# A change to a kernel

A Trainium2 kernel in raw Bass. Each change is traced through the code before it is run; then its result is given, and at the end why.

## The inputs

From the reference program:

~~~python
D_MODEL = 1024
BATCH = 1
SEQ = 256
DEPTH = 2
EPS = 1e-6
CONV_WIDTH = 4
LRU_WIDTH = D_MODEL // 2
LRU_BLOCKS = 8
LRU_BLOCK = LRU_WIDTH // LRU_BLOCKS
LRU_C = 8.0
ATT_HEAD_DIM = 64
ATT_Q_HEADS = (D_MODEL // 2) // ATT_HEAD_DIM
ATT_KV_HEADS = 2
ATT_GROUPS = ATT_Q_HEADS // ATT_KV_HEADS
ATT_Q_WIDTH = ATT_Q_HEADS * ATT_HEAD_DIM
ATT_KV_WIDTH = ATT_KV_HEADS * ATT_HEAD_DIM
WINDOW = 128
ROPE_THETA = 10000.0
EVEN_IN_COLS = 2 * LRU_WIDTH + ATT_Q_WIDTH + 2 * ATT_KV_WIDTH
EVEN_MIX_WIDTH = LRU_WIDTH + ATT_Q_WIDTH
D_FF_DENSE = 2816
GDN_HEADS = 8
GDN_HEAD_DIM = 128
GDN_WIDTH = GDN_HEADS * GDN_HEAD_DIM
GDN_CHUNK = 64
ODD_IN_COLS = 4 * GDN_WIDTH + 2 * GDN_HEADS
N_EXPERTS = 8
TOP_K = 2
D_FF_EXPERT = 3584
N_EVEN = (DEPTH + 1) // 2
N_ODD = DEPTH // 2
HEAD_DIM = 64
N_HEADS = D_MODEL // HEAD_DIM
HEADS_A = (N_HEADS * 3) // 8
HEADS_B = N_HEADS // 4
HEADS_C = N_HEADS - HEADS_A - HEADS_B
D_A = HEADS_A * HEAD_DIM
D_B = HEADS_B * HEAD_DIM
CONV_A_WIDTH = 31
def setup_inputs(seed=0):
    out = dict(first_inputs(seed))
    for name, value in second_inputs(seed + 1).items():
        if name != "x":
            out[name + "_2"] = value
    return out
def setup_inputs(seed=0):
    import zlib
    import numpy as np
    out = dict(_drawn_inputs(seed))
    spreads = {}
    factors = {'e_k_norm': 7.249}
    for name, (base, spread) in spreads.items():
        noise = np.random.default_rng([zlib.crc32(name.encode()), seed]).standard_normal(out[name].shape)
        drawn = base * np.exp(spread * noise) if base else spread * noise
        out[name] = jnp.asarray(drawn.astype(out[name].dtype))
    for name, factor in factors.items():
        out[name] = (out[name] * factor).astype(out[name].dtype)
    return out
~~~

## The kernel

This version passes the check below. Parts that the changes do not touch are left out, as marked.

~~~python
from contextlib import ExitStack
import numpy as np
# ... lines 3 to 8 stand in the diff
AX = mybir.AxisListType
P = 128
SEQ, D = 256, 1024
NT = SEQ // P
KT = D // P
HALF = 512
# ... lines 15 to 17 left out
LT = LRU // P
CONV = 4
HQ, HKV, DH = 8, 2, 64
HK = HQ + HKV
LRU_C = 8.0
NEG = -1e30
# ... lines 24 to 29 stand in the diff
FC = 512
NC = FE // FC
DA, DB, DC = 384, 256, 384
AT = DA // P
TAPS_A, TAPS_C = 31, 3
HB = 4
LAYERS2 = 2
def columns(items):
    at, where = 0, {}
    for name, width in items:
        where[name] = (at, at + width)
        at += width
    return where, at
# ... lines 43 to 46 left out
SMALL_COLS, SMALL_W = columns([
    ("g0", KT), ("g1", KT), ("g2", KT), ("g3", KT),
# ... lines 49 to 53 left out
SMALL2_COLS, SMALL2_W = columns([
    ("g0", KT), ("g1", KT), ("g2", KT), ("conv_a_w", AT * TAPS_A), ("conv_a_b", AT),
# ... lines 56 to 72 left out
def place(nc, ctx, w):
    m = Place()
    def sb(name, width, dt=F32):
        return ctx.enter_context(nc.sbuf_tensor(name, [P, width], dt))
    def cut(t, at, *dims):
        n = 1
        for d in dims:
            n *= d
        ap = t[:, at:at + n]
        if len(dims) == 2:
            return ap.rearrange("p (a b) -> p a b", b=dims[1])
        if len(dims) == 3:
            return ap.rearrange("p (a b c) -> p a b c", b=dims[1], c=dims[2])
        return ap
    m.w = w
    m.sig = Signals(nc, ctx)
    m.ps = [ctx.enter_context(nc.psum_tensor(f"bank{i}", [P, HALF], F32)) for i in range(8)]
    m.mslot = [sb(f"mslot{i}", KT * HALF) for i in range(4)]
    m.res = cut(sb("res", NT * D), 0, NT, D)
    m.xn = cut(sb("xn", NT * D), 0, NT, D)
    m.xT = cut(sb("xT", KT * SEQ), 0, KT, SEQ)
    consts = sb("consts", CONST_W)
    small = sb("small", SMALL_W)
    small2 = sb("small2", LAYERS2 * SMALL2_W)
    m.consts, m.small, m.small2 = consts, small, small2
    m.c = {n: consts[:, a:b] for n, (a, b) in CONST_COLS.items()}
    m.s = {n: small[:, a:b] for n, (a, b) in SMALL_COLS.items()}
    m.s2 = [{n: small2[:, l * SMALL2_W + a:l * SMALL2_W + b] for n, (a, b) in SMALL2_COLS.items()}
            for l in range(LAYERS2)]
    stats = sb("stats", 32)
    m.ss, m.ms, m.sd, m.rstd = stats[:, 0:2], stats[:, 2:4], stats[:, 4:6], stats[:, 6:8]
    tiny = sb("tiny", 400)
# ... lines 105 to 117 stand in the diff
    e_in, e_out, o_in, o_out = w["e_w_in"][0], w["e_w_out"][0], w["o_w_in"][0], w["o_w_out"][0]
    out = [cols(e_in, 0, 512), cols(e_in, 512, 1024), cols(e_in, 1024, 1536), cols(e_in, 1536, 1792)]
    out += [cols(e_out, 0, 512), cols(e_out, 512, 1024)]
    out += [cols(o_in, 512 * i, 512 * i + 512) for i in range(8)]
    out += [cols(o_out, 0, 512), cols(o_out, 512, 1024)]
    for l in range(LAYERS2):
        w_in, w_out, at = w["w_in_2"][l], w["w_out_2"][l], 0
        for width in (DA, DA, 2 * DB, DC, DC, DC):
            out.append(cols(w_in, at, at + width))
            at += width
        out += [cols(w_out, 0, 512), cols(w_out, 512, 1024)]
    return out
B_EVEN, B_ODD, B_SECOND = 0, 6, 16
# ... lines 131 to 134 left out
    if i >= 4:
        block_used(sp, m, i - 4)
    if i >= B_SECOND and i < B_SECOND + 4:
        sp.wait_ge(m.sig["r_end"], 1)
    sp.dma_start(mblock(m, i), m.blocks[i][0]).then_inc(m.sig[f"m_in{i % 4}"], 16)
def block_used(eng, m, i):
# ... lines 141 to 169 stand in the diff
        dve.wait_ge(s["small_in"], 16)
    else:
        dve.drain()
    dve.tensor_tensor_reduce(m.xn[:, 0, :], m.res[:, 0, :], m.res[:, 0, :], 1.0, 0.0, ALU.mult, ALU.add,
                             m.ss[:, 0:1])
    dve.drain()
    dve.wait_ge(s["n_ss"], u + 1)
    dve.tensor_scalar(m.ms, m.ss, 1.0 / D, EPS, ALU.mult, ALU.add).then_inc(s["n_ms"], 1)
    dve.wait_ge(s["n_std"], u + 1)
    dve.reciprocal(m.rstd, m.sd).then_inc(s["n_rstd"], 1)
# ... lines 180 to 192 stand in the diff
        act.wait_ge(s["small_in"], 16)
    else:
        act.wait_ge(s["res_ready"], u)
    act.activation(m.xn[:, 1, :], m.res[:, 1, :], ACT.Square, accum_out=m.ss[:, 1:2]).then_inc(s["n_ss"], 1)
    act.wait_ge(s["n_ms"], u + 1)
    act.activation(m.sd, m.ms, ACT.Sqrt).then_inc(s["n_std"], 1)
# ... lines 199 to 204 stand in the diff
        for k in (2 * b, 2 * b + 1):
            act.activation(m.xT[:, k, :], m.ps[b][:, (k % 2) * SEQ:(k % 2 + 1) * SEQ], ACT.Copy,
                           scale=gain[:, k:k + 1]).then_inc(s["n_xT_a"], 1)
def norm_pe(pe, m, u):
    s = m.sig
    if u == 0:
        pe.wait_ge(s["const_in"], 16)
    pe.wait_ge(s["n_xn_d"], u + 1)
    pe.wait_ge(s["n_xn_a"], u + 1)
    for b in range(4):
        for k in (2 * b, 2 * b + 1):
            for t in range(NT):
# ... lines 217 to 224 stand in the diff
        block_in(pe, m, i + half)
        for t in range(NT):
            for k in range(KT):
                last = pe.matmul(m.ps[4 + 2 * t + half][:, :], yT[:, k, t * P:(t + 1) * P],
                                 mblock(m, i + half)[:, k, :], start=(k == 0), stop=(k == KT - 1))
            if t == NT - 1:
                last.then_inc(s[f"m_used{(i + half) % 4}"], 1)
            else:
                last.then_inc(s["o_done"], 1)
def out_dve(dve, m, i, n, scale=1.0):
    s = m.sig
    for half in range(2):
        for t in range(NT):
            if t == NT - 1:
                block_used(dve, m, i + half)
            else:
                dve.wait_ge(s["o_done"], 2 * n + half + 1)
            r = m.res[:, t, half * HALF:(half + 1) * HALF]
            last = dve.tensor_tensor(r, m.ps[4 + 2 * t + half][:, :], r, ALU.add)
# ... lines 244 to 274 stand in the diff
    gate(1)
    down(0, first=True)
    up(1)
    with pe.Fori(2, NU) as u:
        gate(u)
# ... lines 280 to 303 stand in the diff
            r = m.res[:, t, half * HALF:(half + 1) * HALF]
            last = dve.scalar_tensor_tensor(r, m.ps[4 + 2 * t + half][:, :], scale, r, ALU.mult, ALU.add)
    last.then_inc(s["res_ready"], 1)
def softplus_head(dve, x, neg, mag):
    dve.tensor_scalar(neg, x, -1.0, None, ALU.mult)
    dve.drain()
# ... lines 310 to 330 left out
def steps(names):
    value, seen = {}, []
    for i, name in enumerate(names.split()):
        seen.append(name)
# ... lines 335 to 338 left out
def even_mem(m):
    e = Place()
    e.xc, e.gl, e.rg, e.gi = (m.scr(i * 1024, LT, SEQ) for i in range(4))
    e.aa, e.th, e.hh = (m.scr(i * 1024, LT, SEQ) for i in range(4, 7))
# ... lines 343 to 355 left out
    e.pT1 = m.xT.rearrange("p k t -> p (k t)").rearrange("p (n h q) -> p n h q", n=2, h=HQ)
# ... lines 357 to 360 left out
def even_pe(pe, m):
    s, e, c = m.sig, even_mem(m), m.c
    for i, bank in ((0, 0), (1, 2)):
        block_in(pe, m, i)
        for j in range(LT):
            for k in range(KT):
                last = pe.matmul(m.ps[bank + j // 2][:, (j % 2) * SEQ:(j % 2 + 1) * SEQ],
                                 mblock(m, i)[:, k, j * P:(j + 1) * P], m.xT[:, k, :],
                                 start=(k == 0), stop=(k == KT - 1))
        last.then_inc(s[f"m_used{i}"], 1)
    for i in (2, 3):
        block_in(pe, m, i)
        width = m.blocks[i][1]
        for t in range(NT):
            for k in range(KT):
                last = pe.matmul(m.ps[2 * i + t][:, 0:width], m.xT[:, k, t * P:(t + 1) * P],
# ... lines 377 to 380 left out
    for bank, name, done in ((0, "w_a", "e_r"), (2, "w_i", "e_i")):
        for j in range(LT):
            last = pe.matmul(m.ps[bank + j // 2][:, (j % 2) * SEQ:(j % 2 + 1) * SEQ],
                             m.s[name][:, j * P:(j + 1) * P], e.xc[:, j, :], start=True, stop=True)
        last.then_inc(s[done], 1)
# ... lines 386 to 394 left out
    def score(n, h, bank, at):
        rows = slice((h % 2) * DH, (h % 2 + 1) * DH)
        return pe.matmul(m.ps[bank][:, at:at + (n + 1) * P], e.qT[rows, h // 2, n * P:(n + 1) * P],
                         e.kT[rows, h // (HQ // HKV), 0:(n + 1) * P], start=True, stop=True)
    for h in range(HQ):
        last = score(0, h, 4 + h % 2, (h // 2) * P)
    last.then_inc(s["e_sc"], 1)
    for h in range(4):
        last = score(1, h, 6 + h % 2, (h // 2) * 2 * P)
# ... lines 404 to 406 left out
        last = score(1, h, 4 + h % 2, (h // 2 - 2) * 2 * P)
# ... lines 408 to 410 left out
        last = pe.transpose(m.ps[4 + h // 4][:, (h % 4) * P:(h % 4 + 1) * P], e.p0[:, h, :], c["ident"])
        if h % 4 == 3:
            last.then_inc(s["e_pT"], 1)
    for n in range(2):
        for h in range(HQ):
            bank = (6, 7, 0, 1)[2 * n + h // 4]
            last = pe.transpose(m.ps[bank][:, (h % 4) * P:(h % 4 + 1) * P], e.p1[:, h, n * P:(n + 1) * P], c["ident"])
# ... lines 418 to 433 left out
def even_act(act, m):
    s, e = m.sig, even_mem(m)
    act.wait_ge(s["e_dve"], E_DVE["lamabs", 1])
    act.activation(e.lexp, e.lmag, ACT.Exp, scale=-1.0).then_inc(s["e_act"], 1)
# ... lines 438 to 443 left out
    for bank, out, bias, wait in ((0, e.rg, "b_a", "e_r"), (2, e.gi, "b_i", "e_i")):
        act.wait_ge(s[wait], 1)
        for j in range(LT):
            act.activation(out[:, j, :], m.ps[bank + j // 2][:, (j % 2) * SEQ:(j % 2 + 1) * SEQ], ACT.Sigmoid,
                           bias=m.s[bias][:, j:j + 1]).then_inc(s["e_act"], 1)
    act.wait_ge(s["e_qkT"], 1)
    for t in range(NT):
        act.activation(e.qT[:, :, t * P:(t + 1) * P], m.ps[4 + t][:, :].rearrange("p (a t) -> p a t", a=4),
                       ACT.Copy).then_inc(s["e_act"], 1)
    act.wait_ge(s["e_dve"], E_DVE["L", 1])
    act.activation(e.aa, e.rg, ACT.Exp).then_inc(s["e_act"], 1)
    act.activation(e.th, e.rg, ACT.Tanh, scale=-1.0).then_inc(s["e_act"], 1)
    act.wait_ge(s["e_dve"], E_DVE["u2", 1])
    act.activation(e.th, e.hh, ACT.Sqrt).then_inc(s["e_act"], 1)
# ... lines 458 to 465 left out
    for i, bank in ((1, 4), (3, 6), (5, 0)):
        act.wait_ge(s["e_pT"], i)
        out = e.pT0[:, 0:4, :] if i == 1 else e.pT1[:, i // 4, 0:4, :]
        act.activation(out, m.ps[bank][:, :].rearrange("p (a t) -> p a t", a=4), ACT.Copy).then_inc(s["e_act"], 1)
    act.wait_ge(s["e_o"], 1)
    act.activation(e.yT[:, LT:KT, 0:P], m.ps[2][:, :].rearrange("p (a t) -> p a t", a=4),
                   ACT.Copy).then_inc(s["e_act"], 1)
def even_dve(dve, m):
# ... lines 474 to 494 left out
    for t in range(NT):
        dve.tensor_copy(e.q10[:, t, 0:HALF], m.ps[4 + t][:, :])
        dve.tensor_copy(e.q10[:, t, HALF:HK * DH], m.ps[6 + t][:, 0:P])
# ... lines 498 to 512 left out
    for t in range(NT):
# ... lines 514 to 516 left out
        for a, op in ((0, ALU.subtract), (1, ALU.add)):
# ... lines 518 to 522 left out
        k = e.qr[:, t, HALF:HK * DH].rearrange("p (h d) -> p h d", h=HKV)
        last = dve.tensor_copy(e.kd[:, t].rearrange("p h (a d) -> p h a d", a=2), bc(k, 2, 2))
# ... lines 525 to 536 left out
    for half in range(2):
        dve.wait_ge(s["e_sc"], 2 + half)
        for b in range(2):
            bank = (6, 4)[half] + b
            dve.scalar_tensor_tensor(p1[:, b, 2 * half:2 * half + 2], m.ps[bank][:, :].rearrange("p (a k) -> p a k", a=2),
# ... lines 542 to 548 left out
    dve.tensor_tensor(e.es, sm["sinks"], e.mx, ALU.subtract)
# ... lines 550 to 552 left out
    dve.tensor_tensor(e.hh, e.aa, e.aa, ALU.mult)
    dve.tensor_tensor(e.gi, e.gi, e.xc, ALU.mult)
    dve.drain()
    dve.scalar_tensor_tensor(e.hh, e.hh, 1.0, e.th, ALU.add, ALU.mult).then_inc(s["e_dve"], 1)
# ... lines 557 to 559 left out
    for j in range(LT):
        dve.tensor_tensor_scan(e.hh[:, j, :], e.aa[:, j, :], e.gi[:, j, :], 0.0, ALU.mult, ALU.add)
    dve.drain()
    dve.tensor_tensor(e.yT[:, 0:LT, :], e.hh, e.gl, ALU.mult).then_inc(s["e_dve"], 1)
# ... lines 564 to 571 left out
    for i, bank in ((2, 5), (4, 7), (6, 1)):
        dve.wait_ge(s["e_pT"], i)
        out = e.pT0[:, 4:8, :] if i == 2 else e.pT1[:, i // 2 - 2, 4:8, :]
        dve.tensor_copy(out, m.ps[bank][:, :].rearrange("p (a t) -> p a t", a=4)).then_inc(s["e_dve"], 1)
# ... lines 576 to 578 left out
def odd_mem(m):
# ... lines 580 to 583 left out
    o.K, o.BK, o.Q, o.QD, o.BGK, o.BV, o.KD, o.knT, o.bkT, o.qnT, o.qdT, o.dec, o.gb, o.TT, o.S = buf[:15]
# ... lines 585 to 587 left out
    o.sg = m.xT.rearrange("p k t -> p (k t)").rearrange("p (t d) -> p t d", t=NT)
    names = "x neg mag ex z z2 p sp ea eb beta g eG ekd ss sd r oss osd orr".split()
    o.v = {n: m.tiny(16 * i, 16) for i, n in enumerate(names)}
# ... lines 591 to 593 left out
def heads4(bank):
    return bank[:, :].rearrange("p (h e) -> p h e", h=4)
def odd_pe(pe, m):
    s, o, c = m.sig, odd_mem(m), m.c
    w_ab = m.s["w_ab"].rearrange("p (k n) -> p k n", k=KT)
    for t in range(NT):
        for k in range(KT):
            last = pe.matmul(m.ps[0][:, t * 16:(t + 1) * 16], m.xT[:, k, t * P:(t + 1) * P], w_ab[:, k, :],
                             start=(k == 0), stop=(k == KT - 1))
    last.then_inc(s["d_ab"], 1)
    for b in range(6):
# ... lines 605 to 608 left out
        for j in range(4):
            for k in range(KT):
                last = pe.matmul(m.ps[2 + 2 * (b % 2) + j // 2][:, (j % 2) * SEQ:(j % 2 + 1) * SEQ],
                                 mblock(m, i)[:, k, j * P:(j + 1) * P], m.xT[:, k, :],
# ... lines 613 to 619 left out
    for half in range(2):
        i = B_ODD + 6 + half
        block_in(pe, m, i)
        for t in range(NT):
            for k in range(KT):
                last = pe.matmul(m.ps[((6, 7), (0, 1))[half][t]][:, :], m.xT[:, k, t * P:(t + 1) * P],
                                 mblock(m, i)[:, k, :], start=(k == 0), stop=(k == KT - 1))
        last.then_inc(s[f"m_used{i % 4}"], 1)
    for t in range(NT):
# ... lines 629 to 641 left out
        for part, bank in ((0, 4), (1, 6), (2, 0)):
            for h in range(GH):
                last = pe.transpose(m.ps[bank + h // 4][:, (h % 4) * P:(h % 4 + 1) * P],
# ... lines 645 to 648 left out
        if t == 1:
            pe.wait_ge(s["d_pool"], 2)
            back.append((o.QD, 2))
        for src, bank in back:
            for h in range(GH):
                last = pe.transpose(m.ps[bank + h // 4][:, (h % 4) * P:(h % 4 + 1) * P], src[:, h, :], c["ident"])
# ... lines 655 to 657 left out
        for rhs, bank in ((o.bkT, 4), (o.qnT, 6)):
            for h in range(GH):
                last = pe.matmul(m.ps[bank + h // 4][:, (h % 4) * P:(h % 4 + 1) * P], o.knT[:, h, :], rhs[:, h, :],
# ... lines 661 to 667 left out
        for k in range(1, NLEV):
# ... lines 669 to 679 left out
            for g in range(2):
                pe.wait_ge(s["d_Yc"], n + g + 1)
                for h in range(4 * g, 4 * g + 4):
                    cols = slice((h % 4) * P, (h % 4 + 1) * P)
                    if k < NLEV - 1:
                        pe.matmul(m.ps[2 + g][:, cols], o.TT[:, h, :], o.Y[:, h, :], start=True, stop=True)
                    last = pe.matmul(m.ps[4 + g][:, cols], o.Y[:, h, :], o.TT[:, h, :], start=True, stop=True)
# ... lines 687 to 705 left out
        for h in range(GH):
            cols = slice((h % 4) * P, (h % 4 + 1) * P)
            if t == 1:
                pe.matmul(m.ps[2 + h // 4][:, cols], o.qdT[:, h, :], o.S[:, h, :], start=True, stop=False)
            last = pe.matmul(m.ps[2 + h // 4][:, cols], o.AT[:, h, :], o.U[:, h, :], start=(t == 0), stop=True)
# ... lines 711 to 725 left out
def odd_pool(pool, m):
    s, o, v = m.sig, odd_mem(m), odd_mem(m).v
    for t in range(NT):
        pool.wait_ge(s["d_tok"], t + 1)
        pool.wait_ge(s["d_eG"], 1)
        th = slice(t * GH, (t + 1) * GH)
# ... lines 732 to 743 left out
def odd_norm_act(act, m, o, t):
    act.wait_ge(m.sig["d_oss"], t + 1)
    th = slice(t * GH, (t + 1) * GH)
    act.activation(o.v["osd"][:, th], o.v["oss"][:, th], ACT.Sqrt).then_inc(m.sig["d_osd"], 1)
def odd_act(act, m):
    s, o, v = m.sig, odd_mem(m), odd_mem(m).v
    act.wait_ge(s["d_gabs"], 1)
    act.activation(v["ex"], v["mag"], ACT.Exp, scale=-1.0)
    act.activation(v["ea"], m.s["a_log"], ACT.Exp)
    act.activation(v["eb"].rearrange("p (t h) -> p t h", t=NT), o.ab.rearrange("p (t n) -> p t n", t=NT)[:, :, GH:16],
                   ACT.Exp, scale=-1.0)
# ... lines 755 to 759 left out
    for half in range(2):
        block_used(act, m, B_ODD + 6 + half)
    for half in range(2):
        for t in range(NT):
            act.activation(o.sg[:, t, half * HALF:(half + 1) * HALF], m.ps[((6, 7), (0, 1))[half][t]][:, :], ACT.Silu)
# ... lines 765 to 769 left out
    for t in range(NT):
# ... lines 771 to 773 left out
        for g in range(2):
            act.activation(o.Q[:, 4 * g:4 * g + 4, :], heads4(m.ps[4 + g]), ACT.Copy).then_inc(s["d_Qa"], 1)
        act.wait_ge(s["d_ms"], t + 1)
        act.activation(v["sd"], v["ss"], ACT.Sqrt).then_inc(s["d_sd"], 1)
        for i, (out, bank) in enumerate(((o.knT, 4), (o.qnT, 0))):
            act.wait_ge(s["d_tr2"], 3 * t + 1 + 2 * i)
            for g in range(2):
                last = act.activation(out[:, 4 * g:4 * g + 4, :], heads4(m.ps[bank + g]), ACT.Copy)
            last.then_inc(s["d_tr2a"], 1)
        for g in range(2):
            act.wait_ge(s["d_T0p"], 2 * t + g + 1)
            act.activation(o.T[:, 4 * g:4 * g + 4, :], heads4(m.ps[g]), ACT.Copy).then_inc(s["d_T0a"], 1)
        for k in range(1, NLEV):
            n = 2 * ((NLEV - 1) * t + k - 1)
            for g in range(2):
                act.wait_ge(s["d_Y"], n + g + 1)
                act.activation(o.Y[:, 4 * g:4 * g + 4, :], heads4(m.ps[g]), ACT.Copy).then_inc(s["d_Yc"], 1)
# ... lines 791 to 793 left out
        for g in range(2):
            last = act.activation(o.U[:, 4 * g:4 * g + 4, :], heads4(m.ps[g]), ACT.Copy)
        last.then_inc(s["d_Ua"], 1)
        if t == 1:
            act.wait_ge(s["d_W"], 1)
            for g in range(2):
                last = act.activation(o.WT[:, 4 * g:4 * g + 4, :], heads4(m.ps[6 + g]), ACT.Copy)
            last.then_inc(s["d_Wa"], 1)
        act.wait_ge(s["d_O"], t + 1)
        for g in range(2):
            last = act.activation(o.o[:, t, 4 * g:4 * g + 4, :], heads4(m.ps[2 + g]), ACT.Copy)
        last.then_inc(s["d_oev"], 1)
        if t == 0:
            act.wait_ge(s["d_S"], 1)
            for g in range(2):
                last = act.activation(o.S[:, 4 * g:4 * g + 4, :], heads4(m.ps[4 + g]), ACT.Copy)
            last.then_inc(s["d_Sa"], 1)
    odd_norm_act(act, m, o, 1)
    for t in range(NT):
        act.wait_ge(s["d_otr"], t + 1)
        act.activation(o.yT[:, 0:4, t * P:(t + 1) * P], heads4(m.ps[4 * (1 - t)]), ACT.Copy).then_inc(s["d_ota"], 1)
def odd_dve(dve, m):
# ... lines 816 to 833 left out
    for b in range(6):
# ... lines 835 to 846 left out
        if b == 3:
# ... lines 848 to 850 left out
            dve.tensor_tensor(o.G[:, 16:32], o.G[:, 16:32], o.G[:, 0:16], ALU.subtract).then_inc(s["d_Gs"], 1)
            dve.tensor_copy(o.gb, bc(th("g", 0), 2, P)).then_inc(s["d_gb"], 1)
    for t in range(NT):
# ... lines 854 to 893 left out
        for i, (out, bank) in enumerate(((o.LT, 4), (o.AT, 6))):
# ... lines 895 to 897 left out
            for g in range(2):
                last = dve.tensor_tensor(out[:, 4 * g:4 * g + 4, :], heads4(m.ps[bank + g]),
# ... lines 900 to 905 left out
        dve.tensor_tensor(o.TT, bc(c["ident"], 1, GH), o.TT, ALU.subtract).then_inc(s["d_T0"], 1)
        for k in range(1, NLEV):
            n = 2 * ((NLEV - 1) * t + k - 1)
            for g in range(2):
                dve.wait_ge(s["d_Z"], n + g + 1)
                hs = slice(4 * g, 4 * g + 4)
                if k < NLEV - 1:
                    dve.tensor_tensor(o.T[:, hs, :], o.T[:, hs, :], heads4(m.ps[2 + g]), ALU.subtract)
                dve.tensor_tensor(o.TT[:, hs, :], o.TT[:, hs, :], heads4(m.ps[4 + g]), ALU.subtract)
# ... lines 915 to 921 left out
        else:
            dve.wait_ge(s["d_WS"], 1)
            dve.wait_ge(s["d_Ua"], 2)
            for g in range(2):
                hs = slice(4 * g, 4 * g + 4)
                last = dve.tensor_tensor(o.U[:, hs, :], o.U[:, hs, :], heads4(m.ps[4 + g]), ALU.subtract)
# ... lines 928 to 933 left out
def odd_norm_dve(dve, m, o, t):
    s, x = m.sig, o.o[:, t]
    th = slice(t * GH, (t + 1) * GH)
# ... lines 937 to 950 left out
def moe_mem(m):
# ... lines 952 to 956 left out
    r.silu = m.scr(1792, FC)
    r.h = m.scr(2304, FC)
    r.hT = m.scr(2816, FC // P, P)
    r.y = m.scr(3328, D)
# ... lines 961 to 963 left out
    at = [0]
    def tiny(n):
        at[0] += n
        return m.tiny(at[0] - n, n)
    te = lambda ap: ap.rearrange("p (t e) -> p t e", t=NT)
    r.lg, r.eq, r.sel1, r.sel2, r.sel, r.lg2, r.gate, r.rk1 = (te(tiny(NT * NE)) for _ in range(8))
# ... lines 970 to 974 left out
def moe_load(sp, m):
# ... lines 976 to 979 left out
    def gate_up(q, e, c):
        sp.wait_ge(s["r_gdone"], q * NC + c + 1)
        sp.dma_start(r.wg, wg[bass.ds(e, 1), :, :, bass.ds(c * FC, FC)].rearrange("e p k f -> p (e k) f")).then_inc(s["r_gin"], 16)
        sp.wait_ge(s["r_udone"], q * NC + c + 1)
        sp.dma_start(r.wu, wu[bass.ds(e, 1), :, :, bass.ds(c * FC, FC)].rearrange("e p k f -> p (e k) f")).then_inc(s["r_uin"], 16)
    def down(q, e, c, slot, used):
        sp.wait_ge(s["r_ddone"], used)
        sp.dma_start(r.wd[slot], wd[bass.ds(e, 1), :, bass.ds(c * (FC // P), FC // P), :]
                     .rearrange("e p k n -> p (e k) n")).then_inc(s[f"r_din{slot}"], 16)
    def expert(q, e):
        gate_up(q, e, 0)
        gate_up(q, e, 1)
        down(q, e, 0, 0, q * NC + 1)
        gate_up(q, e, 2)
        down(q, e, 1, 1, q * NC + 1)
        with sp.Fori(1, 3) as j:
            gate_up(q, e, 2 * j + 1)
            down(q, e, 2 * j, 0, q * NC + 2 * j)
            gate_up(q, e, 2 * j + 2)
            down(q, e, 2 * j + 1, 1, q * NC + 2 * j + 1)
        down(q, e, NC - 1, 0, q * NC + NC - 1)
    sp.wait_ge(s["r_q"], 1)
    rounds = sp.value_load(m.q_int[0:1, 1:2], min_val=1, max_val=2)
    with sp.Fori(0, rounds) as n:
        with sp.Fori(0, NE) as e:
            expert(n * NE + e, e)
def moe_steps(eng, m):
    eng.wait_ge(m.sig["r_q"], 1)
    return eng.value_load(m.q_int[0:1, 0:1], min_val=NE, max_val=2 * NE)
def moe_pe(pe, m):
    s, r, c = m.sig, moe_mem(m), m.c
    router = m.s["router"].rearrange("p (k e) -> p k e", k=KT)
    for t in range(NT):
        for k in range(KT):
            last = pe.matmul(m.ps[0][:, t * NE:(t + 1) * NE], m.xT[:, k, t * P:(t + 1) * P], router[:, k, :],
# ... lines 1015 to 1032 left out
    def inner(bank, w, arrived, done, i):
        pe.wait_ge(s[arrived], i * 16 + 16)
        for k in range(KT):
            last = pe.matmul(m.ps[bank][:, :], r.xgT[:, k, :], w[:, k, :], start=(k == 0), stop=(k == KT - 1))
        last.then_inc(s[done], 1)
# ... lines 1038 to 1042 left out
    def down(i, slot, uses, first=False, final=False):
        pe.wait_ge(s["r_hTd"], i + 1)
        pe.wait_ge(s[f"r_din{slot}"], uses * 16)
        for k in range(FC // P):
            for half in range(2):
                last = pe.matmul(m.ps[3 + half][:, :], r.hT[:, k, :], r.wd[slot][:, k, half * HALF:(half + 1) * HALF],
                                 start=first and k == 0, stop=final and k == FC // P - 1)
        last.then_inc(s["r_ddone"], 1)
    def chunk(i, slot, uses, first=False):
        pe.wait_ge(s["r_silu"], i)
        inner(0, r.wg, "r_gin", "r_gdone", i)
        turn(i - 1)
        inner(1, r.wu, "r_uin", "r_udone", i)
        down(i - 1, slot, uses, first=first)
    gather(0)
    with pe.Fori(0, steps) as q:
# ... lines 1059 to 1061 left out
        inner(0, r.wg, "r_gin", "r_gdone", i)
        inner(1, r.wu, "r_uin", "r_udone", i)
# ... lines 1064 to 1067 left out
        chunk(i + 1, 0, q * 4 + 1, first=True)
        chunk(i + 2, 1, q * 3 + 1)
        with pe.Fori(1, 3) as j:
# ... lines 1071 to 1073 left out
        down(i + NC - 1, 0, q * 4 + 4, final=True)
# ... lines 1075 to 1078 left out
        for t in range(NT):
            for half in range(2):
                pe.matmul(m.ps[(5, 6, 7, 2)[2 * t + half]][:, :], r.ohT[:, t * P:(t + 1) * P],
                          r.y[:, half * HALF:(half + 1) * HALF], start=True, stop=True).then_inc(s["r_scat"], 1)
    pe.drain().then_inc(s["r_end"], 1)
def moe_act(act, m):
# ... lines 1085 to 1088 left out
    def gathered(n):
        act.wait_ge(s["r_gath"], n + 1)
        for k in range(4):
            last = act.activation(r.xgT[:, k, :], m.ps[0][:, k * P:(k + 1) * P], ACT.Copy, scale=m.s["g3"][:, k:k + 1])
        last.then_inc(s["r_xga"], 1)
    def silu(i):
        act.wait_ge(s["r_gdone"], i + 2)
        act.wait_ge(s["r_h"], i + 1)
        act.activation(r.silu, m.ps[0][:, :], ACT.Silu).then_inc(s["r_silu"], 1)
    gathered(0)
    with act.Fori(0, steps) as q:
        silu(q * NC)
        act.wait_ge(s["r_ohT"], q + 1)
        act.activation(r.ohT, m.ps[7][:, 0:SEQ], ACT.Copy).then_inc(s["r_ohTa"], 1)
        with act.Fori(1, NC) as c:
            silu(q * NC + c)
        act.wait_ge(s["r_ddone"], q * NC + NC + 1)
        act.activation(r.y[:, 0:HALF], m.ps[3][:, :], ACT.Copy).then_inc(s["r_ya"], 1)
        gathered(q + 1)
def moe_dve(dve, m):
# ... lines 1109 to 1128 left out
    dve.tensor_tensor(r.ex, r.m2, r.m1, ALU.subtract).then_inc(s["r_e"], 1)
# ... lines 1130 to 1139 left out
    dve.tensor_tensor(r.gate, r.sel1, r.sel2, ALU.add)
# ... lines 1141 to 1145 left out
    for n in range(2):
        cols = slice(n * NE, (n + 1) * NE)
        dve.tensor_scalar(r.rank[:, :, cols], r.rk1, -1.0 - n * P, None, ALU.add)
        dve.tensor_copy(r.gates[:, :, cols], r.gate)
# ... lines 1150 to 1158 left out
    def one_hot(n):
        for t in range(NT):
            rank, gate = r.rank[:, t, bass.ds(n, 1)], r.gates[:, t, bass.ds(n, 1)]
            dve.tensor_scalar(r.oh[:, t, :], c["iota"], rank, None, ALU.is_equal)
            dve.tensor_scalar(r.ohg[:, t, :], c["iota"], rank, gate, ALU.is_equal, ALU.mult)
# ... lines 1164 to 1170 left out
    def hidden(i):
        dve.wait_ge(s["r_udone"], i + 2)
        dve.wait_ge(s["r_silu"], i + 1)
        dve.tensor_tensor(r.h, r.silu, m.ps[1][:, :], ALU.mult).then_inc(s["r_h"], 1)
    def turned(i):
        dve.wait_ge(s["r_hT"], i + 1)
        dve.tensor_copy(r.hT, m.ps[2][:, :].rearrange("p (j t) -> p j t", j=FC // P)).then_inc(s["r_hTd"], 1)
# ... lines 1178 to 1180 left out
    with dve.Fori(0, steps) as q:
        hidden(q * NC)
        with dve.Fori(1, NC) as ch:
            turned(q * NC + ch - 1)
            hidden(q * NC + ch)
# ... lines 1186 to 1189 left out
        dve.tensor_copy(r.y[:, HALF:D], m.ps[4][:, :]).then_inc(s["r_yd"], 1)
        gathered(q + 1)
        for t in range(NT):
            for half in range(2):
                dve.wait_ge(s["r_scat"], q * 4 + 2 * t + half + 1)
                x = m.res[:, t, half * HALF:(half + 1) * HALF]
                last = dve.tensor_tensor(x, x, m.ps[(5, 6, 7, 2)[2 * t + half]][:, :], ALU.add)
# ... lines 1197 to 1199 left out
def second_mem(m):
# ... lines 1201 to 1208 left out
    c.xh = m.scr(8080, NT, DA)
# ... lines 1210 to 1217 left out
def two_banks(m, bank, x, i):
    if i == 0:
        return m.ps[bank][:, :].rearrange("p (a t) -> p a t", a=2), x[:, 0:2, :]
    return m.ps[bank + 1][:, 0:SEQ], x[:, 2, :]
def second_pe(pe, m, l):
    s, c, base = m.sig, second_mem(m), B_SECOND + 8 * l
    def project(j, bank):
        block_in(pe, m, base + j)
        for a in range(AT):
            for k in range(KT):
                last = pe.matmul(m.ps[bank + a // 2][:, (a % 2) * SEQ:(a % 2 + 1) * SEQ],
                                 mblock(m, base + j)[:, k, a * P:(a + 1) * P], m.xT[:, k, :],
# ... lines 1230 to 1234 left out
    for t in range(NT):
        for k in range(KT):
            last = pe.matmul(m.ps[4 + t][:, :], m.xT[:, k, t * P:(t + 1) * P], mblock(m, base + 2)[:, k, :],
# ... lines 1238 to 1244 left out
    for t in range(NT):
        for h in range(HB):
            at = t * DB + h * 64
            last = pe.matmul(m.ps[4][:, at:at + 64], c.ws[:, h, :], c.v[:, t, h * 64:(h + 1) * 64],
# ... lines 1249 to 1251 left out
    for j in range(DB // P):
        for t in range(NT):
            at = j * SEQ + t * P
            last = pe.transpose(m.ps[5][:, at:at + P], c.y[:, t, j * P:(j + 1) * P], m.c["ident"])
# ... lines 1256 to 1262 left out
    for t in range(NT):
        pe.wait_ge(s["c_xh"], 2 * l + t + 1)
        for a in range(AT):
            last = pe.transpose(m.ps[2 + t][:, a * P:(a + 1) * P], c.xh[:, t, a * P:(a + 1) * P], m.c["ident"])
# ... lines 1267 to 1271 left out
def second_act(act, m, l):
# ... lines 1273 to 1276 left out
        last = act.activation(dst, src, ACT.Sigmoid)
# ... lines 1278 to 1280 left out
        last = act.activation(c.g[:, t, :], m.ps[4 + t][:, :], ACT.Gelu_apprx_tanh)
    last.then_inc(s["c_gb"], 1)
    for j, bank, out in ((3, 6, c.cbs), (4, 0, c.ccs), (5, 2, c.cxs)):
        block_used(act, m, base + j)
        for i in range(2):
            src, dst = two_banks(m, bank, out, i)
            last = act.activation(dst, src, ACT.Copy)
# ... lines 1288 to 1292 left out
    act.activation(c.mixT[:, AT:AT + 2, :], m.ps[5][:, :].rearrange("p (j t) -> p j t", j=2),
                   ACT.Copy).then_inc(s["c_ybT"], 1)
    act.wait_ge(s["c_ms"], 2 * l + 2)
    act.activation(c.sd[:, 2:4], c.var[:, 2:4], ACT.Sqrt).then_inc(s["c_sd"], 1)
    for t in range(NT):
        act.wait_ge(s["c_tr2"], 2 * l + t + 1)
        for a in range(AT):
            last = act.activation(c.mixT[:, a, t * P:(t + 1) * P], m.ps[2 + t][:, a * P:(a + 1) * P], ACT.Silu,
                                  scale=p["ln_a_g"][:, a:a + 1], bias=p["ln_a_b"][:, a:a + 1])
    last.then_inc(s["c_ya"], 1)
def second_dve(dve, m, l):
# ... lines 1304 to 1346 left out
    for t in range(NT):
        dve.tensor_scalar(c.xh[:, t, :], m.ps[t][:, 0:DA], c.mv[2 + t][:, 0:1], c.r[:, 2 + t:3 + t],
                          ALU.subtract, ALU.mult).then_inc(s["c_xh"], 1)
# ... lines 1350 to 1361 left out
def second_gate_scale(dve, m, c, l, p):
# ... lines 1363 to 1365 left out
    for t in range(NT):
        dve.tensor_scalar(c.v[:, t, :], c.g[:, t, DB:2 * DB], c.mv[t][:, 0:1], c.r[:, t:t + 1],
                          ALU.subtract, ALU.mult)
# ... lines 1369 to 1384 left out
            pool.tensor_tensor(c.zacc, c.zacc, c.zt, ALU.add)
            pool.drain()
    pool.tensor_tensor(c.mixT[:, AT + 2:KT, :], c.zacc, c.cbs, ALU.mult).then_inc(s["c_yc"], 1)
NAMES = [
    "x", "e_w_in", "e_w_out", "e_ffn_w_gate", "e_ffn_w_up", "e_ffn_w_down", "o_w_in", "o_w_out",
    "o_moe_w_gate", "o_moe_w_up", "o_moe_w_down", "ffn1_w_gate_2", "ffn1_w_up_2", "ffn1_w_down_2",
# ... lines 1391 to 1396 stand in the diff
        m.blocks = mix_blocks(w)
        s = m.sig
        gain2 = [[m.s2[l][f"g{i}"] for i in range(3)] for l in range(LAYERS2)]
        block = ctx.enter_context(nc.Block())
        @block.sync
        def _(sp):
# ... lines 1403 to 1420 left out
            if STAGES >= 5:
                for l in range(LAYERS2):
                    first = B_SECOND + 8 * l
                    def ahead(first=first):
                        for i in range(first, first + 4):
                            load_block(sp, m, i)
                    ffn_load(sp, m, 1 + 2 * l, w["ffn1_w_gate_2"][l], w["ffn1_w_up_2"][l], w["ffn1_w_down_2"][l], ahead)
                    for i in range(first + 4, first + 8):
# ... lines 1429 to 1432 left out
                sp.dma_start(final_gain(m), w["final"]).then_inc(s["final_in"], 16)
# ... lines 1434 to 1457 left out
                    norm_pe(pe, m, 5 + 3 * l)
                    second_pe(pe, m, l)
                    norm_pe(pe, m, 6 + 3 * l)
                    ffn_pe(pe, m, 2 + 2 * l)
        @block.scalar
        def _(act):
# ... lines 1464 to 1470 stand in the diff
                odd_act(act, m)
            if STAGES >= 4:
                norm_act(act, m, 3, m.s["g3"])
# ... lines 1474 to 1484 stand in the diff
        def _(dve):
# ... lines 1486 to 1492 stand in the diff
                odd_dve(dve, m)
            if STAGES >= 4:
                norm_dve(dve, m, 3, m.s["g3"])
                moe_dve(dve, m)
# ... lines 1497 to 1507 stand in the diff
                dve.wait_ge(s["n_xn_a"], 11)
                for t in range(NT):
                    last = dve.tensor_tensor(m.xn[:, t, :], m.xn[:, t, :], final_gain(m), ALU.mult)
                dve.drain().then_inc(s["out_ready"], 1)
        @block.gpsimd
        def _(pool):
# ... lines 1514 to 1518 left out
def final_gain(m):
    return m.xT.rearrange("p k t -> p (k t)")[:, 0:D]
def constants():
    i = np.arange(P)
    f = np.float32
    half = DH // 2
    inv = (f(10000.0) ** (-np.arange(half, dtype=f) / f(half))).astype(f)
    ang = np.arange(SEQ, dtype=f)[:, None] * inv[None, :]
    turn = lambda a: a.astype(f).reshape(NT, P, half).transpose(1, 0, 2).reshape(P, NT * half)
    level = []
    for k in range(NLEV):
        level.append((((i[None, :] >> k) & 1) == 1) & ((i[:, None] >> k) == (i[None, :] >> k) - 1))
    q, k = i[:, None] + P, np.arange(2 * P)[None, :]
    parts = {
# ... lines 1533 to 1543 left out
    return np.concatenate([parts[n] for n in CONST_COLS], 1).astype(f)
# ... lines 1545 to 1550 left out
def block_diagonal(a):
    out = np.zeros((P, LT, P), a.dtype)
    for h in range(a.shape[0]):
        r = slice((h % 2) * 64, (h % 2 + 1) * 64)
        out[r, h // 2, r] = a[h]
    return out.reshape(P, LT * P)
def kernel(**inputs):
# ... lines 1558 to 1560 left out
    parts = {
        "g0": by_partition(a["ln_mix"][0]), "g1": by_partition(a["ln_ffn"][0]),
# ... lines 1563 to 1575 left out
    small = np.concatenate([parts[n] for n in SMALL_COLS], 1)
    small2 = []
    for l in range(LAYERS2):
        parts = {
            "g0": by_partition(a["ffn1_norm_2"][l]), "g1": by_partition(a["mix_norm_2"][l]),
# ... lines 1581 to 1587 left out
        small2.append(np.concatenate([parts[n] for n in SMALL2_COLS], 1))
# ... lines 1589 to 1591 left out
    arrays["final"] = np.ascontiguousarray(rows(a["final_norm_2"]))
    arrays["consts"] = np.ascontiguousarray(constants())
    nc = bacc.Bacc("TRN2", target_bir_lowering=False, num_devices=1)
    w = {n: nc.dram_tensor(f"in_{n}", v.shape, F32, kind="ExternalInput").ap() for n, v in arrays.items()}
    out = nc.dram_tensor("out_x", (1, SEQ, D), F32, kind="ExternalOutput").ap()
# ... lines 1597 to 1599 left out
~~~

## The check

Each version is built for the chip and then run in the instruction-level simulator with its race detector on. The run must end, and the outputs must be finite and agree with the reference within bounds. A version can fail by a data race, a semaphore race, a deadlock, NaN or inf, wrong values, a read of memory that it has not written, or a refusal by the build. The simulator fills memory that was never written with NaN and refuses most reads of bytes that still belong to an earlier tile.

## Change 1, to the kernel above

~~~diff
--- before.py
+++ after.py
@@ -3,6 +3,7 @@
 import concourse.bass as bass
 from concourse import mybir
 F32 = mybir.dt.float32
+F32R = mybir.dt.float32r
 I32 = mybir.dt.int32
 ALU = mybir.AluOpType
 ACT = mybir.ActivationFunctionType
@@ -24,6 +25,7 @@
 DFF = 2816
 FU = 256
 NU = DFF // FU
+PIECE = KT * FU
 GH = 8
 NLEV = 7
 NE, FE = 8, 3584
@@ -105,13 +107,20 @@
     m.tiny = lambda i, n: tiny[:, i:i + n]
     m.q_int = sb("q_int", 2, I32)
     R = 23600
-    scratch = sb("scratch", R)
-    m.scr = lambda at, *dims: cut(scratch, at, *dims)
-    f0 = R - 3 * KT * FU
-    m.fslot = [cut(scratch, f0 + i * KT * FU, KT, FU) for i in range(2)]
-    m.fslot.append(cut(scratch, f0 + 2 * KT * FU, FU // P, D))
-    m.f_limit = f0
+    with nc.sbuf_tensor("scratch", [P, R], F32) as scratch:
+        m.scr = lambda at, *dims: cut(scratch, at, *dims)
+    f0 = R - 3 * PIECE
+    m.splits = {u: i for i, u in enumerate((1, 4, 6, 7, 9))}
+    m.fslot = [m.scr(f0 + i * PIECE, PIECE) for i in range(3)]
+    m.whi = [sb(f"weights_hi{i}", PIECE, F32R) for i in range(3)]
+    m.wlo = [sb(f"weights_lo{i}", PIECE, F32R) for i in range(3)]
+    m.xh, m.xl = cut(sb("x_hi", KT * SEQ, F32R), 0, KT, SEQ), cut(sb("x_lo", KT * SEQ, F32R), 0, KT, SEQ)
+    m.hh, m.hl = sb("hidden_hi", HALF, F32R), sb("hidden_lo", HALF, F32R)
     return m
+def split_product(pe, out, stationary, moving, start, stop):
+    pe.matmul(out, stationary[0], moving[0], start=start, stop=False)
+    pe.matmul(out, stationary[0], moving[1], start=False, stop=False)
+    return pe.matmul(out, stationary[1], moving[0], start=False, stop=stop)
 def mix_blocks(w):
     def cols(t, a, b):
         return t[:, a:b].rearrange("(k p) n -> p k n", p=P), b - a
@@ -141,29 +150,47 @@
     eng.wait_ge(m.sig[f"m_used{i % 4}"], i // 4 + 1)
 def block_in(pe, m, i):
     pe.wait_ge(m.sig[f"m_in{i % 4}"], 16 * (i // 4 + 1))
+def ffn_piece(kind, u):
+    if isinstance(u, int) and u == 0 and kind != "down":
+        return {"gate": 0, "up": 1}[kind]
+    if isinstance(u, int) and u == NU - 1 and kind == "down":
+        return 3 * NU - 1
+    return 3 * u + {"gate": -1, "down": 3, "up": 1}[kind]
+KINDS = {"gate": 0, "up": 1, "down": 2}
 def ffn_load(sp, m, v, w_gate, w_up, w_down, between):
+    s = m.sig
     g = w_gate.rearrange("(k p) f -> p k f", p=P)
     up = w_up.rearrange("(k p) f -> p k f", p=P)
     dn = w_down.rearrange("(k p) n -> p k n", p=P)
-    at = v * NU
+    inner = lambda i: m.fslot[i].rearrange("p (k f) -> p k f", k=KT)
+    def free(kind, u):
+        if isinstance(u, int) and u == 0:
+            if v > 0:
+                sp.wait_ge(s["f_lo"], 3 * NU * (v - 1) + ffn_piece(kind, NU - 1) + 1)
+        elif isinstance(u, int):
+            sp.wait_ge(s["f_lo"], 3 * NU * v + ffn_piece(kind, u - 1) + 1)
+        elif kind == "down":
+            sp.wait_ge(s["f_lo"], 3 * NU * v + 3 * u + 1)
+        else:
+            sp.wait_ge(s["f_lo"], 3 * NU * v + 3 * u - {"gate": 3, "up": 1}[kind])
     def gate_up(u):
-        if not (v == 0 and isinstance(u, int) and u == 0):
-            sp.wait_ge(m.sig["f_gdone"], u + at)
-        sp.dma_start(m.fslot[0], g[:, :, bass.ds(u * FU, FU)]).then_inc(m.sig["f_gin"], 16)
-        if not (v == 0 and isinstance(u, int) and u == 0):
-            sp.wait_ge(m.sig["f_udone"], u + at)
-        sp.dma_start(m.fslot[1], up[:, :, bass.ds(u * FU, FU)]).then_inc(m.sig["f_uin"], 16)
+        free("gate", u)
+        sp.dma_start(inner(0), g[:, :, bass.ds(u * FU, FU)]).then_inc(s["f_gin"], 16)
+        free("up", u)
+        sp.dma_start(inner(1), up[:, :, bass.ds(u * FU, FU)]).then_inc(s["f_uin"], 16)
     def down(u):
-        if not (v == 0 and isinstance(u, int) and u == 0):
-            sp.wait_ge(m.sig["f_ddone"], u + at)
-        sp.dma_start(m.fslot[2], dn[:, bass.ds(u * (FU // P), FU // P), :]).then_inc(m.sig["f_din"], 16)
+        free("down", u)
+        sp.dma_start(m.fslot[2].rearrange("p (k n) -> p k n", n=D),
+                     dn[:, bass.ds(u * (FU // P), FU // P), :]).then_inc(s["f_din"], 16)
     gate_up(0)
     down(0)
     between()
-    with sp.Fori(1, NU) as u:
+    gate_up(1)
+    down(1)
+    with sp.Fori(2, NU) as u:
         gate_up(u)
         down(u)
-def norm_dve(dve, m, u, gain):
+def norm_dve(dve, m, u, gain, split=None):
     s = m.sig
     if u == 0:
         dve.wait_ge(s["x_in"], 16)
@@ -180,13 +207,21 @@
     dve.drain()
     dve.tensor_scalar(m.xn[:, 0, :], m.res[:, 0, :], m.rstd[:, 0:1], None, ALU.mult).then_inc(s["n_xn_d"], 1)
     if gain is None:
+        return
+    if split is not None:
+        split()
+        for k in range(KT):
+            dve.wait_ge(s["n_xh"], 4 * m.splits[u] + k // 2 + 1)
+            last = dve.scalar_tensor_tensor(m.xl[:, k, :], m.ps[k // 2][:, (k % 2) * SEQ:(k % 2 + 1) * SEQ],
+                                            gain[:, k:k + 1], m.xh[:, k, :], ALU.mult, ALU.subtract)
+        last.then_inc(s["n_xl"], 1)
         return
     for b in (0, 2):
         dve.wait_ge(s["n_tr"], 4 * u + b + 1)
         for k in (2 * b, 2 * b + 1):
             dve.tensor_scalar(m.xT[:, k, :], m.ps[b][:, (k % 2) * SEQ:(k % 2 + 1) * SEQ], gain[:, k:k + 1],
                               None, ALU.mult).then_inc(s["n_xT_d"], 1)
-def norm_act(act, m, u, gain):
+def norm_act(act, m, u, gain, split=None):
     s = m.sig
     if u == 0:
         act.wait_ge(s["x_in"], 16)
@@ -199,6 +234,15 @@
     act.wait_ge(s["n_rstd"], u + 1)
     act.activation(m.xn[:, 1, :], m.res[:, 1, :], ACT.Copy, scale=m.rstd[:, 1:2]).then_inc(s["n_xn_a"], 1)
     if gain is None:
+        return
+    if split is not None:
+        split()
+        for k in range(KT):
+            act.wait_ge(s["n_tr"], 4 * u + k // 2 + 1)
+            last = act.activation(m.xh[:, k, :], m.ps[k // 2][:, (k % 2) * SEQ:(k % 2 + 1) * SEQ], ACT.Copy,
+                                  scale=gain[:, k:k + 1])
+            if k % 2 == 1:
+                last.then_inc(s["n_xh"], 1)
         return
     for b in (1, 3):
         act.wait_ge(s["n_tr"], 4 * u + b + 1)
@@ -217,8 +261,12 @@
                 at = (k % 2) * SEQ + t * P
                 last = pe.transpose(m.ps[b][:, at:at + P], m.xn[:, t, k * P:(k + 1) * P], m.c["ident"])
         last.then_inc(s["n_tr"], 1)
-    pe.wait_ge(s["n_xT_d"], 4 * u + 4)
-    pe.wait_ge(s["n_xT_a"], 4 * u + 4)
+    if u in m.splits:
+        pe.wait_ge(s["n_xl"], m.splits[u] + 1)
+    else:
+        n = u - sum(i < u for i in m.splits)
+        pe.wait_ge(s["n_xT_d"], 4 * n + 4)
+        pe.wait_ge(s["n_xT_a"], 4 * n + 4)
 def out_pe(pe, m, i, yT):
     s = m.sig
     for half in range(2):
@@ -244,31 +292,41 @@
     last.then_inc(s["res_ready"], 1)
 def ffn_pe(pe, m, v):
     s, at = m.sig, v * NU
-    hT = m.scr(0, FU // P, SEQ)
-    def inner(u, slot, bank, arrived, done):
-        pe.wait_ge(s[arrived], (u + at) * 16 + 16)
+    def parts(kind, n):
+        i = KINDS[kind]
+        return [t[i][:, :].rearrange("p (k n) -> p k n", n=n) for t in (m.whi, m.wlo)]
+    def split_in(kind, u):
+        pe.wait_ge(s["f_lo"], 3 * at + ffn_piece(kind, u) + 1)
+    def inner(kind, bank, done):
+        hi, lo = parts(kind, FU)
         for j in range(FU // P):
+            cols = slice(j * P, (j + 1) * P)
             for k in range(KT):
-                last = pe.matmul(m.ps[bank][:, j * SEQ:(j + 1) * SEQ], m.fslot[slot][:, k, j * P:(j + 1) * P],
-                                 m.xT[:, k, :], start=(k == 0), stop=(k == KT - 1))
+                last = split_product(pe, m.ps[bank][:, j * SEQ:(j + 1) * SEQ], (hi[:, k, cols], lo[:, k, cols]),
+                                     (m.xh[:, k, :], m.xl[:, k, :]), start=(k == 0), stop=(k == KT - 1))
         last.then_inc(s[done], 1)
     def gate(u):
+        split_in("gate", u)
         if not (v == 0 and isinstance(u, int) and u == 0):
             pe.wait_ge(s["f_silu"], u + at)
-        inner(u, 0, 0, "f_gin", "f_gdone")
+        inner("gate", 0, "f_gdone")
     def up(u):
+        split_in("up", u)
         if not (v == 0 and isinstance(u, int) and u == 0):
             pe.wait_ge(s["f_h"], u + at)
-        inner(u, 1, 1, "f_uin", "f_udone")
+        inner("up", 1, "f_udone")
     def down(u, first=False, final=False):
-        pe.wait_ge(s["f_din"], (u + at) * 16 + 16)
+        split_in("down", NU - 1 if final else u)
         pe.wait_ge(s["f_h"], u + at + 1)
+        hi, lo = parts("down", D)
+        hh, hl = (t[:, :].rearrange("p (k t) -> p k t", t=SEQ) for t in (m.hh, m.hl))
         for k in range(FU // P):
             for t in range(NT):
                 for half in range(2):
-                    last = pe.matmul(m.ps[4 + 2 * t + half][:, :], hT[:, k, t * P:(t + 1) * P],
-                                     m.fslot[2][:, k, half * HALF:(half + 1) * HALF],
-                                     start=first and k == 0, stop=final and k == FU // P - 1)
+                    cols, tok = slice(half * HALF, (half + 1) * HALF), slice(t * P, (t + 1) * P)
+                    last = split_product(pe, m.ps[4 + 2 * t + half][:, :], (hh[:, k, tok], hl[:, k, tok]),
+                                         (hi[:, k, cols], lo[:, k, cols]),
+                                         start=first and k == 0, stop=final and k == FU // P - 1)
         last.then_inc(s["f_ddone"], 1)
     gate(0)
     up(0)
@@ -280,24 +338,64 @@
         down(u - 1)
         up(u)
     down(NU - 1, final=True)
+def ffn_parts_free(eng, m, v, kind, u):
+    if not (v == 0 and isinstance(u, int) and u == 0):
+        eng.wait_ge(m.sig[f"f_{kind[0]}done"], u + v * NU)
+def ffn_hi(act, m, v, kind, u):
+    i, at = KINDS[kind], v * NU
+    act.wait_ge(m.sig[f"f_{kind[0]}in"], (u + at) * 16 + 16)
+    ffn_parts_free(act, m, v, kind, u)
+    act.activation(m.whi[i][:, :], m.fslot[i], ACT.Copy).then_inc(m.sig["f_hi"], 1)
+def ffn_lo(dve, m, v, kind, u):
+    i, at = KINDS[kind], v * NU
+    dve.wait_ge(m.sig["f_hi"], 3 * at + ffn_piece(kind, u) + 1)
+    ffn_parts_free(dve, m, v, kind, u)
+    dve.tensor_tensor(m.wlo[i][:, :], m.fslot[i], m.whi[i][:, :], ALU.subtract).then_inc(m.sig["f_lo"], 1)
 def ffn_act(act, m, v):
     s, at = m.sig, v * NU
-    silu = m.scr(HALF, HALF)
+    silu = ffn_silu(m)
     def one(u):
         act.wait_ge(s["f_gdone"], u + at + 1)
         if not (v == 0 and isinstance(u, int) and u == 0):
             act.wait_ge(s["f_h"], u + at)
         act.activation(silu, m.ps[0][:, :], ACT.Silu).then_inc(s["f_silu"], 1)
     one(0)
-    with act.Fori(1, NU) as u:
+    ffn_hi(act, m, v, "gate", 1)
+    ffn_hi(act, m, v, "down", 0)
+    ffn_hi(act, m, v, "up", 1)
+    with act.Fori(1, NU - 1) as u:
         one(u)
+        ffn_hi(act, m, v, "gate", u + 1)
+        ffn_hi(act, m, v, "down", u)
+        ffn_hi(act, m, v, "up", u + 1)
+    one(NU - 1)
+    ffn_hi(act, m, v, "down", NU - 1)
+def ffn_silu(m):
+    return m.xT.rearrange("p k t -> p (k t)")[:, 0:HALF]
 def ffn_dve(dve, m, v, scale):
     s, at = m.sig, v * NU
-    silu, h = m.scr(HALF, HALF), m.scr(0, HALF)
-    with dve.Fori(0, NU) as u:
+    silu, h = ffn_silu(m), m.xT.rearrange("p k t -> p (k t)")[:, HALF:2 * HALF]
+    def hidden(u):
         dve.wait_ge(s["f_udone"], u + at + 1)
         dve.wait_ge(s["f_silu"], u + at + 1)
-        dve.tensor_tensor(h, m.ps[1][:, :], silu, ALU.mult).then_inc(s["f_h"], 1)
+        dve.tensor_tensor(h, m.ps[1][:, :], silu, ALU.mult)
+        dve.drain()
+        if not (v == 0 and isinstance(u, int) and u == 0):
+            dve.wait_ge(s["f_ddone"], u + at)
+        dve.tensor_copy(m.hh[:, :], h)
+        dve.drain()
+        dve.tensor_tensor(m.hl[:, :], h, m.hh[:, :], ALU.subtract).then_inc(s["f_h"], 1)
+    ffn_lo(dve, m, v, "gate", 1)
+    ffn_lo(dve, m, v, "down", 0)
+    hidden(0)
+    ffn_lo(dve, m, v, "up", 1)
+    with dve.Fori(1, NU - 1) as u:
+        ffn_lo(dve, m, v, "gate", u + 1)
+        ffn_lo(dve, m, v, "down", u)
+        hidden(u)
+        ffn_lo(dve, m, v, "up", u + 1)
+    ffn_lo(dve, m, v, "down", NU - 1)
+    hidden(NU - 1)
     dve.wait_ge(s["f_ddone"], at + NU)
     for t in range(NT):
         for half in range(2):
@@ -1391,6 +1489,12 @@
     "w_in_2", "w_out_2", "ffn2_w_gate_2", "ffn2_w_up_2", "ffn2_w_down_2",
 ]
 STAGES = 99
+def start_hi(act, m, v):
+    ffn_hi(act, m, v, "gate", 0)
+    ffn_hi(act, m, v, "up", 0)
+def start_lo(dve, m, v):
+    ffn_lo(dve, m, v, "gate", 0)
+    ffn_lo(dve, m, v, "up", 0)
 def build(nc, w, out):
     with ExitStack() as ctx:
         m = place(nc, ctx, w)
@@ -1464,7 +1568,7 @@
             norm_act(act, m, 0, m.s["g0"])
             even_act(act, m)
             if STAGES >= 2:
-                norm_act(act, m, 1, m.s["g1"])
+                norm_act(act, m, 1, m.s["g1"], lambda: start_hi(act, m, 0))
                 ffn_act(act, m, 0)
             if STAGES >= 3:
                 norm_act(act, m, 2, m.s["g2"])
@@ -1474,11 +1578,11 @@
                 moe_act(act, m)
             if STAGES >= 5:
                 for l in range(LAYERS2):
-                    norm_act(act, m, 4 + 3 * l, gain2[l][0])
+                    norm_act(act, m, 4 + 3 * l, gain2[l][0], lambda: start_hi(act, m, 1 + 2 * l))
                     ffn_act(act, m, 1 + 2 * l)
                     norm_act(act, m, 5 + 3 * l, gain2[l][1])
                     second_act(act, m, l)
-                    norm_act(act, m, 6 + 3 * l, gain2[l][2])
+                    norm_act(act, m, 6 + 3 * l, gain2[l][2], lambda: start_hi(act, m, 2 + 2 * l))
                     ffn_act(act, m, 2 + 2 * l)
                 norm_act(act, m, 10, None)
         @block.vector
@@ -1486,7 +1590,7 @@
             norm_dve(dve, m, 0, m.s["g0"])
             even_dve(dve, m)
             if STAGES >= 2:
-                norm_dve(dve, m, 1, m.s["g1"])
+                norm_dve(dve, m, 1, m.s["g1"], lambda: start_lo(dve, m, 0))
                 ffn_dve(dve, m, 0, 1.0)
             if STAGES >= 3:
                 norm_dve(dve, m, 2, m.s["g2"])
@@ -1497,11 +1601,11 @@
             if STAGES >= 5:
                 dve.wait_ge(s["small2_in"], 16)
                 for l in range(LAYERS2):
-                    norm_dve(dve, m, 4 + 3 * l, gain2[l][0])
+                    norm_dve(dve, m, 4 + 3 * l, gain2[l][0], lambda: start_lo(dve, m, 1 + 2 * l))
                     ffn_dve(dve, m, 1 + 2 * l, 0.5)
                     norm_dve(dve, m, 5 + 3 * l, gain2[l][1])
                     second_dve(dve, m, l)
-                    norm_dve(dve, m, 6 + 3 * l, gain2[l][2])
+                    norm_dve(dve, m, 6 + 3 * l, gain2[l][2], lambda: start_lo(dve, m, 2 + 2 * l))
                     ffn_dve(dve, m, 2 + 2 * l, 0.5)
                 norm_dve(dve, m, 10, None)
                 dve.wait_ge(s["final_in"], 16)
~~~

### Trace

1. The hunks in order.
 - `F32R` and `PIECE = KT * FU` (2048 columns) are added.
 - `place` takes `scratch` in a closed `with`, then allocates `whi`, `wlo`, `xh`, `xl`, `hh`, `hl`. `f_limit` goes.
 - `split_product` issues three matmuls for one.
 - `ffn_piece` and `ffn_load` have slots freed by `f_lo`, with units 0 and 1 peeled.
 - `norm_dve` and `norm_act` gain a split path: banks 0 to 3, `n_xh`, `n_xl`.
 - `norm_pe` recounts `n_xT_d` and `n_xT_a`.
 - `ffn_pe` reads the parts through `f_lo`.
 - `ffn_hi`/`ffn_lo` make the parts. `ffn_act` and `ffn_dve` move `silu` and `h` from scratch into `m.xT`, columns 0:512 and 512:1024.
 - `start_hi`/`start_lo` are called from the split norms.

2. Do the new tensors overlap the weight slots? `scratch` has 23600 columns and is released before they are allocated. If they reuse its base, `whi` takes 0:6144, `wlo` 6144:12288, `xh` to 14336, `xl` to 16384, `hh` to 16896 and `hl` to 17408. `f0 = 23600 - 6144 = 17456`. The slots start 48 columns higher, so DMA landings and parts stay apart. The printed lines allocate no SBUF tensor after `place`.

3. Can parts be written while a mixer still reads scratch? `start_hi` comes after `n_rstd` of that norm, and ACT had waited on `res_ready`. That follows the output matmuls over `yT` or `mixT`, or the end of the MoE. DVE's `start_lo` waits on `f_hi`. After an FFN, DVE waits `f_ddone >= at + NU` before raising `res_ready`. These overlays are ordered.

4. Piece numbers. ACT issues gate0, up0, gate1, down0, up1, gate2, down1, up2 and so on, ending gate10, down9, up10, down10. `ffn_piece` gives 0, 1, 2, 3, 4, 5, 6, 7, and at the end 29, 30, 31, 32. DVE keeps the same order, with `hidden` between. PE's `down(u - 1)` in its loop gives 3u, which for u=10 is 30. The final one gives 32. The counts agree.

5. Slot release. For u=1 SP waits `f_lo` at 1, 2 and 4. In the loop at u=2 the waits are 3, 5 and 7, one past gate1=2, up1=4 and down1=6. At u=10 down waits 31, one past down9=30. For v=1 unit 0 waits 33, the whole first FFN. `ffn_lo` waits for `f_hi`, so ACT's read of the slot is over as well.

6. Is there a cycle? First trips: PE gate0 and up0 need `f_lo` 1 and 2 from the norm. ACT `one(0)` needs `f_gdone` 1, then writes gate1 hi; down0 is free and up1 needs `f_udone` 1. DVE `hidden(0)` needs `f_udone` 1 and `f_silu` 1. PE down0 needs `f_lo` 4 and `f_h` 1. Middle, u=5: ACT down5 hi waits `f_ddone` 5, given by PE down4 after gate5, and gate5 needs neither down5 nor `hidden(5)`. Last: down10 hi waits `f_ddone` 10 from down9, before up10. `hidden(10)` then needs up10. No cycle appears.

7. Norm counters. Split norms are 1, 4, 6, 7, 9. The others, 0, 2, 3, 5, 8, become n = 0 to 4 with thresholds 4n+4, matching four increments each. ACT increments `n_xh` after both tiles of a bank. DVE waits `4 * m.splits[u] + k // 2 + 1` before reading that bank. The Trainium skill's page on PSUM makes two engines on one bank and quadrant an error; here ACT has left bank b before DVE enters it. PE waits `n_xl` before gate writes bank 0.

8. Operands and flags. ACT and DVE write F32R into SBUF, never a narrow dtype into PSUM. `scalar_tensor_tensor` has one PSUM input and one SBUF input. `split_product` sets start only on its first product and stop only on its third. Gate's j=1 start clears bits of the finished j=0 group, whose data stays, as the skill's PSUM page states. `start` for down is once per bank.

9. `hidden`: `h`, drain, `hh`, drain, `hl`, then `f_h`. Overwriting `hh` waits `f_ddone >= u + at`, so down of the previous unit has read it. `f_h` also lets ACT overwrite `silu`. Both drains cover the same-engine reads.

10. The moved `silu` and `h`: who else touches `m.xT` columns 0:1024? Earlier norms and mixers are ordered by `res_ready` and `n_tr`. One other user is `final_gain(m)`, which is `xT[:, 0:D]` with D = 1024, exactly `silu` plus `h`. SP does `sp.dma_start(final_gain(m), w["final"])` after the last `ffn_load`.

11. What holds that DMA back? In the old code the last `xT` reader was PE in up(10) of FFN 4, so `f_gdone`/`f_udone` at 55 sufficed. Now ACT writes `silu` for unit 10 after `f_gdone` 55, and DVE writes and reads `h` after `f_udone` 55, two more times before `f_h` 55. The hunks add no SP wait on `f_h`. The last printed SP gate inside `ffn_load` is `f_lo` 31 for down(10), which precedes `hidden(10)`, so it cannot cover these accesses. The wait directly before the DMA is in the unprinted, unchanged lines 1429 to 1432. It covers the new accesses only if it was already stronger than the old use required, such as `res_ready`.

12. Weighing. Counters, slots, banks and scratch overlays close. The open place is the final-gain load over `silu` and `h`: the lifetime of `xT[:, 0:1024]` grew past the last up product, and no changed SP line follows it. Without a later wait in the unprinted lines, the DMA write and DVE's last `hidden` are unordered. The forecast is a data race there, with moderate confidence because the deciding wait is not printed.

Verdict before the run: it fails with a data race (chance of passing: 46 in 100).

### Result

The version passed the check.

## Why change 1 passed

A near version failed with a data race:

~~~text
PsumBankConflict: PSUM bank conflict (core 0): DVE READ(bank0) and the earlier Activation READ(bank0) both use PSUM bank 0, partitions 0-31, and nothing orders them: the earlier instruction is Activation instruction #52 and engine DVE is only synchronized with Activation instructions through #51.
Prior Instruction I-4638 : ACT Activation wait:S[n_tr]>=5 out=[dt.float32r@x_hi_set+256:[[2048, 128], [1, 256]]] in=[dt.float32@bank0_set+256:[[512, 128], [1, 256]], 0, dt.float32@small_set+9:[[2192, 128], [1, 1]], 0] func=ActivationFunctionType.Copy  update:S[n_xh]++1
[cut]
~~~

From that version to this one:

~~~diff
--- before.py
+++ after.py
@@ -212,5 +212,5 @@
         split()
         for k in range(KT):
-            dve.wait_ge(s["n_xh"], KT * m.splits[u] + k + 1)
+            dve.wait_ge(s["n_xh"], 4 * m.splits[u] + k // 2 + 1)
             last = dve.scalar_tensor_tensor(m.xl[:, k, :], m.ps[k // 2][:, (k % 2) * SEQ:(k % 2 + 1) * SEQ],
                                             gain[:, k:k + 1], m.xh[:, k, :], ALU.mult, ALU.subtract)
@@ -240,6 +240,8 @@
         for k in range(KT):
             act.wait_ge(s["n_tr"], 4 * u + k // 2 + 1)
-            act.activation(m.xh[:, k, :], m.ps[k // 2][:, (k % 2) * SEQ:(k % 2 + 1) * SEQ], ACT.Copy,
-                           scale=gain[:, k:k + 1]).then_inc(s["n_xh"], 1)
+            last = act.activation(m.xh[:, k, :], m.ps[k // 2][:, (k % 2) * SEQ:(k % 2 + 1) * SEQ], ACT.Copy,
+                                  scale=gain[:, k:k + 1])
+            if k % 2 == 1:
+                last.then_inc(s["n_xh"], 1)
         return
     for b in (1, 3):
@@ -378,7 +380,7 @@
         dve.wait_ge(s["f_silu"], u + at + 1)
         dve.tensor_tensor(h, m.ps[1][:, :], silu, ALU.mult)
+        dve.drain()
         if not (v == 0 and isinstance(u, int) and u == 0):
             dve.wait_ge(s["f_ddone"], u + at)
-        dve.drain()
         dve.tensor_copy(m.hh[:, :], h)
         dve.drain()
~~~

The easiest place to break is the split norm, where ACT and DVE read the same transposed banks in turn. Each bank holds two columns of k. ACT now signals only after the second, `if k % 2 == 1: last.then_inc(s["n_xh"], 1)`, and DVE waits `4 * m.splits[u] + k // 2 + 1` before touching `m.ps[k // 2]`. So ACT has left the bank when DVE enters.

The near version signalled after every k and let DVE start at `KT * m.splits[u] + k + 1`. DVE could then read bank 0 for k=0 while ACT read `bank0_set+256`, the k=1 half, which is I-4638 in the message. The message says DVE was synchronized only through Activation #51, not #52. The columns are disjoint, but the rule is per bank and quadrant, reads against reads included. Both the message and the Trainium skill's page on PSUM state it, and the page reports wrong data and status 1004 on trn2. The near version on a chip was not run.

The counts stay consistent: four increments per split norm, five split norms, and `n = u - sum(i < u for i in m.splits)` rebases the other norms. In `hidden`, the wait on `f_ddone` stands before `m.hh` is overwritten, so the previous down product has read it.

The trace in hindsight. Steps 11 and 12 went wrong. Step 11 notes that the wait before `sp.dma_start(final_gain(m), w["final"])` is not printed, then step 12 forecasts a data race there. The assumption was that this wait covers only the old PE reads of `m.xT`. The printed code shows that the lifetime of `xT[:, 0:1024]` grew, but not that the DMA is unordered; the pass shows that the checker found it ordered. The printed lines support an open question, not a fault. The passing version has no such race reported.

Step 11 also gives the last slot wait as `f_lo` 31. For the last FFN, v=4, `3 * NU * v + 3 * u + 1` is 132 + 30 + 1 = 163; 31 holds only for v=0. The conclusion that it precedes `hidden(10)` is unaffected. Step 5 says that for v=1 unit 0 waits 33: only the down slot does; the gate slot waits 30 and the up slot 32, each one past its own unit-10 piece (29 and 31), which is enough to free that slot.

Step 7 did reach the real risk: it quoted the DVE threshold, placed the increment after both halves of a bank and applied the bank rule. Its closure should have weighed more than the open place.

To carry over. When two engines read one PSUM bank in turn, check that the signal comes after the first engine's last access to the whole bank, since disjoint columns do not separate them. When a buffer's lifetime grows and the next writer's wait is not printed, the place stays open rather than proving a race.
